# A change to a kernel

A Trainium2 kernel in raw Bass. Each change is traced through the code before it is run; then its result is given, and at the end why.

## The inputs

From the reference program:

~~~python
D_MODEL = 1024
BATCH = 1
SEQ = 1024
DEPTH = 1
DEC_BATCH = 8
DEC_SEQ = 8
PAST_LEN = 4096
PAGE_SIZE = 128
N_META = 16
MLA_HEADS = 8
MLA_Q_RANK = 256
MLA_KV_RANK = 128
MLA_NOPE = 64
MLA_ROPE = 32
MLA_V = 64
MLA_WIDTH = MLA_HEADS * MLA_V
MLA_SCALE = (MLA_NOPE + MLA_ROPE) ** -0.5
ROPE_THETA = 10000.0
Q_BLOCK = 128
HG_HEADS = 4
HG_DK = 128
HG_DV = 128
HG_WIDTH = HG_HEADS * HG_DV
HG_CHUNK = 64
N_EXPERTS = 64
TOP_K = 8
D_EXPERT = 256
D_SHARED = 256
ROUTED_SCALE = 2.5
MOE_BLOCK = 128
NORM_EPS = 1e-6
ALPHA = (2.0 * DEPTH) ** 0.25
BETA = (8.0 * DEPTH) ** -0.25
IN_SPLITS = (MLA_Q_RANK, MLA_KV_RANK, MLA_ROPE, HG_HEADS * HG_DK, HG_HEADS * HG_DK,
             HG_WIDTH, HG_WIDTH, D_MODEL, D_MODEL)
D_IN = MLA_Q_RANK + MLA_KV_RANK + MLA_ROPE + 2 * HG_HEADS * HG_DK + 2 * HG_WIDTH + 2 * D_MODEL
kernel_name = 'hybrid_mla_hgrn2_moe_step'
~~~

The reference program's inputs, by name, type and shape:

~~~text
x_prompt: float32 [1, 1024, 1024]
x_sample: float32 [8, 8, 1024]
cache_mla_ckv: float32 [1, 320, 128, 128]
cache_mla_krope: float32 [1, 320, 128, 32]
state_hgrn: float32 [1, 8, 4, 128, 128]
page_table: int32 [8, 32]
meta_tokens: float32 [16, 1024]
hg_lb_logits: float32 [2, 512]
w_in: float32 [1, 1024, 4512]
q_norm: float32 [1, 256]
kv_norm: float32 [1, 128]
w_uq: float32 [1, 256, 768]
w_uk: float32 [1, 128, 8, 64]
w_uv: float32 [1, 128, 8, 64]
hg_norm: float32 [1, 128]
w_br_mla: float32 [1, 512, 1024]
w_br_hg: float32 [1, 512, 1024]
w_out: float32 [1, 1024, 1024]
ln1_g: float32 [1, 1024]
ln1_b: float32 [1, 1024]
router_w: float32 [1, 1024, 64]
router_bias: float32 [1, 64]
w_exp_gate: float32 [1, 64, 1024, 256]
w_exp_up: float32 [1, 64, 1024, 256]
w_exp_down: float32 [1, 64, 256, 1024]
w_sh_gate: float32 [1, 1024, 256]
w_sh_up: float32 [1, 1024, 256]
w_sh_down: float32 [1, 256, 1024]
ln2_g: float32 [1, 1024]
ln2_b: float32 [1, 1024]
~~~

## The kernel

This version passes the check below. Parts that the changes do not touch are left out, as marked.

~~~python
import concourse.bass as bass
from concourse import mybir
from contextlib import ExitStack
import numpy as np
F32 = mybir.dt.float32
F32R = mybir.dt.float32r
BF16 = mybir.dt.bfloat16
I32 = mybir.dt.int32
ALU = mybir.AluOpType
ACT = mybir.ActivationFunctionType
AX = mybir.AxisListType
DM, SEQ, N_META, SAMPLES, NEW, PAST, PAGE = 1024, 1024, 16, 8, 8, 4096, 128
HEADS, NOPE, ROPE, VDIM, QRANK, CKV = 8, 64, 32, 64, 256, 128
HGH, HGD = 4, 128
# ... lines 15 to 27 left out
CH = T // NCH
# ... lines 29 to 48 left out
        self.tensor, self.words, self.at = tensor, words, 0
    def take(self, *shape):
        n = int(np.prod(shape))
        v = self.tensor[:, self.at:self.at + n]
        self.at += n
        assert self.at <= self.words, (self.at, self.words)
        if len(shape) == 2:
            v = v.rearrange("p (a b) -> p a b", a=shape[0])
        if len(shape) == 3:
            v = v.rearrange("p (a b c) -> p a b c", a=shape[0], b=shape[1])
        if len(shape) == 4:
            v = v.rearrange("p (a b c d) -> p a b c d", a=shape[0], b=shape[1], c=shape[2])
        return v
class Steps:
    def __init__(self, eng, sem):
        self.eng, self.sem, self.n = eng, sem, 0
# ... lines 65 to 68 left out
    def settle(self):
        self.eng.wait_ge(self.sem, self.n)
# ... lines 71 to 73 left out
def stage_latents(nc, S, I, O):
    arena, split, PS = S.arena, S.split, S.psum
    HI, LO = 0, 1
# ... lines 77 to 84 left out
    raw_kr = early.take(KD * 2 * ROPE)
# ... lines 86 to 90 left out
    ra, rb = early.take(CH), arena.take(CH)
    wq = arena.take(2, HEADS * (NOPE + 2 * ROPE))
    wnope, wrope, wswap = (wq[:, :, HEADS * a:HEADS * b] for a, b in ((0, NOPE), (NOPE, NOPE + ROPE), (NOPE + ROPE, NOPE + 2 * ROPE)))
    ukT = arena.take(HEADS, 128)
    gq, gkv = arena.take(2), arena.take(1)
    sem = S.sem
# ... lines 97 to 100 left out
    c_ready, kr_ready, rooted = sem("l_c"), sem("l_kr"), sem("l_rooted")
    dve_own = sem("l_dve")
    W_SMALL = 16 * 7
    row_banks = [(S.ckv_rows, CKV, 0, 4, 128), (S.ckv_rows, CKV, 4, 4, 128), (S.ckv_rows, CKV, 8, 1, LAST),
                 (S.kr_rows, ROPE, 0, 8, 128), (S.kr_rows, ROPE, 8, 1, LAST)]
    def queries(n):
        return [("rope", n, 0), ("ropes", n, 0), ("rope", n, 1), ("ropes", n, 1)] + [("qn", n, p) for p in range(4)]
# ... lines 108 to 114 left out
    place = {step: t for t, step in enumerate(order)}
    on_act = [step[0] in ("cq", "ckv", "qn", "uk", "lat", "rows") for step in order]
    def await_free(eng, t):
        eng.wait_ge(act_free if on_act[t] else dve_free, on_act[0:t + 1].count(on_act[t]))
    def bank(t):
        return PS[:, t % 8]
# ... lines 121 to 161 left out
    def _(pe):
        def split_product(t, n, g, out):
            pe.wait_ge(w_lo, g + 1)
            for k in range(KD):
                if g == 0 and k % QK == 0:
                    pe.wait_ge(x_lo, 4 * n + k // QK + 1)
                for j, (a, b) in enumerate(PRODUCTS):
# ... lines 169 to 171 left out
        def product(out, pairs):
            for j, (w, v) in enumerate(pairs):
                ins = pe.matmul(out, w, v, start=(j == 0), stop=(j == len(pairs) - 1))
            ins.then_inc(full, 1)
        for t, (kind, n, a) in enumerate(order):
            out = bank(t)[:, 0:CH]
# ... lines 178 to 181 left out
            elif kind == "kr":
                split_product(t, n, 3, out[0:2 * ROPE])
            elif kind == "nq":
# ... lines 185 to 187 left out
            elif kind == "nkv":
                await_free(pe, place["ckv", n, 0])
                product(out, [(ones, sq[:, n % 2, 2])])
            elif kind == "uk":
                pe.wait_ge(w_small, W_SMALL)
                pe.wait_ge(consts, 16)
                for h in range(4 * a, 4 * a + 4):
                    ins = pe.transpose(bank(t)[0:NOPE, 128 * (h % 4):128 * (h % 4 + 1)], S.wuk[:, NOPE * h:NOPE * (h + 1)], S.ident)
                ins.then_inc(full, 1)
            elif kind in ("qn", "rope", "ropes"):
                pe.wait_ge(c_ready, 3 * n + 2)
                w = {"qn": wnope, "rope": wrope, "ropes": wswap}[kind]
                product(out, [(w[:, j, 128 * a:128 * (a + 1)], cqT[:, j, cols(n)]) for j in range(2)])
            elif kind == "rows":
                pe.wait_ge(c_ready, 9)
                pe.wait_ge(kr_ready, NCH)
                dst, w, first, m, p = row_banks[a]
                src = S.ckvT if w == CKV else S.krT[0:ROPE]
                for i in range(first, first + m):
                    ins = pe.transpose(bank(t)[0:p, w * (i - first):w * (i - first + 1)], src[:, 128 * i:128 * i + p], S.ident[0:w, 0:w])
                ins.then_inc(full, 1)
            elif kind == "lat":
                await_free(pe, place["qn", NCH - 1, 2 * a + 1])
                await_free(pe, place["uk", 0, a])
                for h in range(4 * a, 4 * a + 4):
                    ins = pe.matmul(bank(t)[:, LAST * (h % 4):LAST * (h % 4 + 1)], ukT[0:NOPE, h], S.qh[0:NOPE, h, T - LAST:T],
# ... lines 214 to 216 left out
    def _(act):
        def round_x(q):
# ... lines 219 to 221 left out
            act.copy(x_part(q, HI), quarter(q)).then_inc(x_hi, 1)
        def round_w(g):
            act.wait_ge(w_in[g], 16)
            act.copy(w_part(g, HI), w_raw(g)).then_inc(w_hi, 1)
# ... lines 226 to 230 left out
        for t, (kind, n, a) in enumerate(order):
            out = bank(t)[:, 0:CH]
# ... lines 233 to 244 left out
            elif kind == "ckv":
# ... lines 246 to 250 left out
            elif kind == "uk":
                act.copy(ukT[0:NOPE, 4 * a:4 * a + 4].rearrange("p a b -> p (a b)"), bank(t)[0:NOPE]).then_inc(act_free, 1)
            elif kind == "qn":
                act.mul(S.qh[0:NOPE, 2 * a, cols(n)], out[0:NOPE], SCALE)
                act.mul(S.qh[0:NOPE, 2 * a + 1, cols(n)], out[NOPE:2 * NOPE], SCALE).then_inc(act_free, 1)
            elif kind == "lat":
                act.copy(S.qlat[:, 4 * a:4 * a + 4].rearrange("p h t -> p (h t)"), out[:, 0:4 * LAST]).then_inc(act_free, 1)
            elif kind == "rows":
                dst, w, first, m, p = row_banks[a]
                act.copy(dst[0:p, first:first + m], bank(t)[0:p, 0:w * m].rearrange("p (i c) -> p i c", c=w)).then_inc(act_free, 1)
    @block.vector
    def _(dve):
        own = Steps(dve, dve_own)
        def part_x(q):
            dve.wait_ge(x_hi, q + 1)
            dve.tensor_tensor(x_part(q, LO), quarter(q), x_part(q, HI).bitcast(F32), ALU.subtract).then_inc(x_lo, 1)
        def part_w(g):
            dve.wait_ge(w_hi, g + 1)
            dve.tensor_tensor(w_part(g, LO), w_raw(g), w_part(g, HI).bitcast(F32), ALU.subtract).then_inc(w_lo, 1)
# ... lines 270 to 277 left out
        for t, (kind, n, a) in enumerate(order):
            if on_act[t]:
                continue
            out = bank(t)[:, 0:CH]
            dve.wait_ge(full, t + 1)
            if kind == "kr":
# ... lines 284 to 286 left out
                own.did(dve.tensor_tensor(ra[0:ROPE], out[0:ROPE], cosT[0:ROPE, cols(n)], ALU.mult))
                dve.tensor_tensor(rb[0:ROPE], out[ROPE:2 * ROPE], sinT[ROPE:2 * ROPE, cols(n)], ALU.mult).then_inc(dve_free, 1)
                own.settle()
                await_free(dve, t)
                own.link(dve.tensor_tensor(S.krT[0:ROPE, cols(n)], ra[0:ROPE], rb[0:ROPE], ALU.add))
                dve.sem_inc(kr_ready, 1)
            elif kind == "nq":
                dve.tensor_scalar(rstd[:, 0], out, 1.0 / QRANK, EPS, ALU.mult, ALU.add).then_inc(dve_free, 1)
            elif kind == "nkv":
# ... lines 296 to 301 left out
            elif kind == "rope":
                dve.scalar_tensor_tensor(ra, out, SCALE, cosT[:, cols(n)], ALU.mult, ALU.mult).then_inc(dve_free, 1)
            elif kind == "ropes":
                dve.scalar_tensor_tensor(rb, out, SCALE, sinT[:, cols(n)], ALU.mult, ALU.mult).then_inc(dve_free, 1)
                await_free(dve, t)
                for j in range(4):
                    r = slice(ROPE * j, ROPE * (j + 1))
                    own.did(dve.tensor_tensor(S.qh[NOPE:NOPE + ROPE, 4 * a + j, cols(n)], ra[r], rb[r], ALU.add))
                own.settle()
    S.close(block)
def stage_prompt_attention(nc, S, I, O):
# ... lines 313 to 319 stand in the diff
    causal = arena.take(128)
# ... lines 321 to 327 stand in the diff
    o_full, o_copied, picked = sem("a_of"), sem("a_oc"), sem("a_pick")
    K = NOPE + ROPE
    at, last_in, waits_for, turn = [], [None] * 4, [], 0
    for w, (p, i, e) in enumerate(UNITS):
        n = 1 if i < 4 else 2
        at.append(turn % 4)
        waits_for.append(max((x for x in last_in[turn % 4:turn % 4 + n] if x is not None), default=None))
        for b in range(n):
            last_in[turn % 4 + b] = w
        turn += n
    number, engine_of = {}, {}
    def unit(name, engine):
# ... lines 340 to 346 stand in the diff
    for step in range(2, U + 4):
        if step >= U + 2:
# ... lines 349 to 357 stand in the diff
    def await_copy(eng, name):
        done = sum(1 for other, n in number.items() if n <= number[name] and engine_of[other] == engine_of[name])
        eng.wait_ge(copied_act if engine_of[name] == "A" else copied_dve, done)
    def await_bank(eng, name):
        if number[name] >= 3:
            await_copy(eng, next(other for other, n in number.items() if n == number[name] - 3))
    def span(w):
# ... lines 365 to 370 stand in the diff
        sp.dma_start(causal, I["c_causal"]).then_inc(setup, 16)
        v = lambda o: o.rearrange("a b t c -> (a b t) c")
        w = lambda o: o.rearrange("a s n c -> (a s n) c")
        full = 128 * (NT - 1)
        for dst, dsts, src in ((O[2], O[5], S.ckv_rows), (O[3], O[6], S.kr_rows)):
            sp.dma_start(v(dst)[0:full].rearrange("(i p) c -> p i c", p=128), src[:, 0:NT - 1]).then_inc(kv_out, 16)
            sp.dma_start(v(dst)[full:TP], src[0:TAIL, NT - 1]).then_inc(kv_out, 16)
            sp.dma_start(w(dsts), src[TAIL:LAST, NT - 1]).then_inc(kv_out, 16)
# ... lines 379 to 388 stand in the diff
                p, e = w // 2, w % 2
                c = TAIL + NEW * w
                own.link(pool.tensor_copy(S.qs_c[:, p, 64 * e:64 * (e + 1)].rearrange("p (h t) -> p h t", h=HEADS), S.qlat[:, :, c:c + NEW]))
            elif w == 8:
                own.link(pool.tensor_copy(S.qt_c.rearrange("p (h t) -> p h t", h=HEADS), S.qlat[:, :, 0:TAIL]))
            elif w < 17:
                h = w - 9
                own.link(pool.tensor_copy(S.qt_r[0:ROPE, TAIL * h:TAIL * (h + 1)], S.qh[NOPE:K, h, T - LAST:T - LAST + TAIL]))
            elif w < 49:
                h, p = (w - 17) // 4, (w - 17) % 4
                c = T - LAST + TAIL + 2 * NEW * p
                dst = S.qs_r[0:ROPE, p].rearrange("p (e h t) -> p e h t", e=2, h=HEADS)[:, :, h]
                own.link(pool.tensor_copy(dst, S.qh[NOPE:K, h, c:c + 2 * NEW].rearrange("p (e t) -> p e t", e=2)))
# ... lines 402 to 407 stand in the diff
            name = ("k", p, c)
            await_bank(pe, name)
            pe.matmul(PS[:, bank(name)], S.wuk[:, 128 * p:128 * (p + 1)], S.ckvT[:, 512 * c:512 * (c + 1)],
                      start=True, stop=True).then_inc(staged, 1)
        def value_rows(i):
            name = ("v", i)
            await_bank(pe, name)
            pe.matmul(PS[:, bank(name)], S.ckvT[:, 128 * i:128 * (i + 1)], S.wuv, start=True, stop=True).then_inc(staged, 1)
        def scores(w):
            p, i, e = UNITS[w]
            h = 2 * p + e
            if w % 16 == 0:
# ... lines 420 to 432 stand in the diff
            for c in parts(w):
                name = ("p", w, c)
                await_bank(pe, name)
                for j in range(4 * c, min(4 * c + 4, UNITS[w][1] + 1)):
                    ins = pe.transpose(PS[:, bank(name), 128 * (j % 4):128 * (j % 4 + 1)], probs[:, w % 4, 128 * j:128 * (j + 1)], S.ident)
                ins.then_inc(staged, 1)
        def values(m):
            p, i, _ = UNITS[2 * m]
            if m == 0:
                for t in range(QT):
                    await_copy(pe, ("v", t))
            if m:
                pe.wait_ge(o_copied, m)
            for e in range(2):
                for c in parts(2 * m + e):
                    await_copy(pe, ("p", 2 * m + e, c))
            for j in range(i + 1):
                for e in range(2):
                    h = 2 * p + e
                    ins = pe.matmul(PS[VDIM * e:VDIM * (e + 1), 6, 0:128], vr[:, j, VDIM * h:VDIM * (h + 1)],
                                    pT[:, (2 * m + e) % 4, 128 * j:128 * (j + 1)], start=(j == 0), stop=(j == i), skip_group_check=True)
# ... lines 454 to 465 stand in the diff
                w = step - 2
                turn_probs(w)
# ... lines 468 to 478 stand in the diff
        copy(vr[:, i], PS[:, bank(name)]).then_inc(done, 1)
    def take_probs(eng, copy, w, c, done):
        name = ("p", w, c)
        eng.wait_ge(staged, number[name] + 1)
        n = min(512, span(w) - 512 * c)
# ... lines 484 to 507 stand in the diff
            dve.wait_ge(exp_done, w + 1)
            dve.reciprocal(sums[:, w:w + 1], sums[:, w:w + 1]).then_inc(rinv_ready, 1)
            dve.wait_ge(rinv_ready, w + 1)
            dve.tensor_scalar(probs[:, w % 4, 0:span(w)], probs[:, w % 4, 0:span(w)], sums[:, w:w + 1], None, ALU.mult).then_inc(normed, 1)
        def take_out(m):
# ... lines 513 to 520 stand in the diff
                dve.wait_ge(s_full, step + 1)
                d = 128 * UNITS[step][1]
# ... lines 523 to 540 stand in the diff
    arena.at = mark
def stage_sample_attention(nc, S, I, O):
    arena, PS, sem = S.arena, S.psum, S.sem
    mark = arena.at
    GROUPS = PAST // 512
    PAIRS, HB = SAMPLES // 2, GROUPS // 2
    STEPS = 2 * PAIRS
    REST = LAST
    past_c = arena.take(2, 2 * GROUPS, 4 * CKV)
    past_r = arena.take(2, 2 * GROUPS, 4 * ROPE)
    probs = arena.take(2, 512 * HB)
    kT, krT = arena.take(2 * HB, 512), arena.take(2, 512)
# ... lines 553 to 555 left out
    oX = arena.take(HEADS, LAST)
    oP, oR, oC = arena.take(2, 128), arena.take(PAIRS, 128), arena.take(2, 128)
    smask_b, tmask_b = krT[:, 0, 0:PAIRS * REST // 2].bitcast(BF16), krT[:, 1, 0:TAIL // 2].bitcast(BF16)
# ... lines 559 to 564 left out
    index_ready, consts, pages_in, bf_ready, qr_ready = (sem("s_" + n) for n in ("index", "consts", "pages", "bf", "qr"))
# ... lines 566 to 569 left out
    turned, copied_act, copied_dve = sem("s_turn"), sem("s_cpa"), sem("s_cpd")
    pair_max, pair_w, pair_ready, m_full, m_done, own_s = (sem("s_" + n) for n in ("pm", "pw", "pr", "mf", "md", "own"))
    number, engine_of = {}, {}
    def unit(name, engine):
        number[name], engine_of[name] = len(number), engine
    for j in range(3):
        unit(("tail", j), "AD"[j % 2])
    unit(("rest",), "D")
    unit(("tail_o",), "D")
    def key_units(k):
        for j, name in enumerate([("kr", k, e) for e in range(2)] + [("kc", k, y, e) for y in range(HB) for e in range(2)]):
            unit(name, "DDADDADADA"[j])
    key_units(0)
    for k in range(STEPS + 1):
        if k:
            for y in range(HB):
                unit(("p", k - 1, y), "ADDA"[y])
        if k + 1 < STEPS:
            key_units(k + 1)
        if k in (4, 6):
            unit(("o", (k - 4) // 2), "D")
    unit(("o", 2), "D")
    unit(("o", 3), "D")
    def bank(name):
        return 4 + number[name] % 3
    def await_copy(eng, name):
        done = sum(1 for other, n in number.items() if n <= number[name] and engine_of[other] == engine_of[name])
        eng.wait_ge(copied_act if engine_of[name] == "A" else copied_dve, done)
    def await_bank(eng, name):
        if number[name] >= 3:
            await_copy(eng, next(other for other, n in number.items() if n == number[name] - 3))
    def take_unit(eng, copy, name, dst, src):
        eng.wait_ge(turned, number[name] + 1)
        copy(dst, src).then_inc(copied_act if engine_of[name] == "A" else copied_dve, 1)
    def take_keys(eng, copy, k, j):
        if j < 2:
            take_unit(eng, copy, ("kr", k, j), krT[:, j], PS[:, bank(("kr", k, j))])
        else:
            name = ("kc", k, (j - 2) // 2, j % 2)
            take_unit(eng, copy, name, kT[:, j - 2], PS[:, bank(name)])
    def take_probs(eng, copy, k, y):
        take_unit(eng, copy, ("p", k, y), pT[:, y], PS[:, bank(("p", k, y))])
    block = S.block()
    @block.sync
    def _(sp):
# ... lines 615 to 621 left out
        S.inputs_in = [S.keep(f"h_r{q}") for q in range(3)]
        for q, src in enumerate((I["w_rows"][:, 0:KD * 128], I["x_tiles"][0], I["w_rows"][:, KD * 128:2 * KD * 128])):
            sp.dma_start(S.raw[:, KD * 128 * q:KD * 128 * (q + 1)], src).then_inc(S.inputs_in[q], 16)
    @block.gpsimd
    def _(pool):
# ... lines 627 to 641 left out
        for y in range(HB):
            pool.tensor_copy(qr4[ROPE * y:ROPE * (y + 1)], S.qs_r[0:ROPE]).then_inc(qr_ready, 1)
# ... lines 644 to 648 left out
    def _(pe):
        def turn_keys(k):
            n, hf, s = k // 2, k % 2, (k // 2) % 2
            pe.wait_ge(past_in[s][hf], 64 * (n // 2 + 1))
            for e in range(2):
# ... lines 654 to 656 left out
                for r in range(4):
                    ins = pe.transpose(PS[:, bank(name), 128 * r:128 * (r + 1)], past_r[:, s, at + r], S.ident)
                ins.then_inc(turned, 1)
            for y in range(HB):
                for e in range(2):
                    name = ("kc", k, y, e)
                    await_bank(pe, name)
                    for r in range(4):
                        ins = pe.transpose(PS[:, bank(name), 128 * r:128 * (r + 1)],
                                           past_c[:, s, e * GROUPS + HB * hf + y, CKV * r:CKV * (r + 1)], S.ident)
                    ins.then_inc(turned, 1)
        def scores(k):
# ... lines 669 to 673 left out
            for e in range(2):
                for y in range(HB):
                    pe.matmul(PS[64 * e:64 * (e + 1), y], qr4[ROPE * y:ROPE * (y + 1), n, 64 * e:64 * (e + 1)],
                              krT[ROPE * y:ROPE * (y + 1), e], start=True, stop=False, skip_group_check=True)
# ... lines 678 to 684 left out
        def turn_probs(k):
            for y in range(HB):
# ... lines 687 to 689 left out
                for r in range(4):
                    ins = pe.transpose(PS[:, bank(name), 128 * r:128 * (r + 1)], probs[:, k % 2, 512 * y + 128 * r:512 * y + 128 * (r + 1)], S.ident)
# ... lines 692 to 706 left out
        def turn_out(n):
# ... lines 708 to 710 left out
            pe.transpose(PS[:, bank(name), 0:128], oC[:, n % 2], S.ident).then_inc(turned, 1)
        pe.wait_ge(bf_ready, 2)
# ... lines 713 to 717 left out
        for g in range(3):
            n = 512 if g < 2 else TAIL
            pe.matmul(PS[:, g, 0:n], S.qt_r[0:ROPE], S.krT[0:ROPE, 512 * g:512 * g + n], start=False, stop=g < 2)
        for n in range(PAIRS):
            pe.matmul(PS[:, 3, REST * n:REST * (n + 1)], S.qs_r[0:ROPE, n], S.krT[0:ROPE, T - REST:T], start=False, stop=False, skip_group_check=True)
# ... lines 723 to 725 left out
        for j in range(3):
            name = ("tail", j)
            for r in range(4 if j < 2 else 1):
                m = 128 if j < 2 else TAIL
                ins = pe.transpose(PS[0:m, bank(name), 128 * r:128 * (r + 1)], probs[:, 0, 512 * j + 128 * r:512 * j + 128 * r + m], S.ident)
# ... lines 731 to 733 left out
        for n in range(PAIRS):
            ins = pe.transpose(PS[0:REST, bank(("rest",)), 128 * n:128 * (n + 1)], pR[:, n], S.ident)
# ... lines 736 to 749 left out
        pe.transpose(PS[:, bank(("tail_o",)), 0:128], oP[:, 0], S.ident).then_inc(turned, 1)
# ... lines 751 to 819 left out
    def _(dve):
# ... lines 821 to 824 left out
        dve.tensor_copy(smask_b, smask).then_inc(bf_ready, 1)
        dve.tensor_copy(tmask_b, tmask).then_inc(bf_ready, 1)
# ... lines 827 to 850 left out
        def join(n):
# ... lines 852 to 861 left out
            if n >= 2:
                dve.wait_ge(turned, number[("o", n - 2)] + 1)
# ... lines 864 to 866 left out
        def take_out(n):
            name = ("o", n)
            dve.wait_ge(turned, number[name] + 1)
# ... lines 870 to 872 left out
            ins.then_inc(copied_dve, 1)
# ... lines 874 to 894 left out
    arena.at = mark
def stage_recurrence_inputs(nc, S, I, O):
    arena, split, PS, sem = S.arena, S.split, S.psum, S.sem
    HI, LO = 0, 1
# ... lines 899 to 912 left out
    number = {piece: q for q, piece in enumerate(pieces)}
# ... lines 914 to 941 left out
    def _(pe):
        for g in range(2):
            for i in range(NT):
# ... lines 945 to 948 left out
                if g == 0:
                    pe.wait_ge(parted, number["x", i] + 1)
                for k in range(KD):
                    p = 4 * g + k // 2
                    if i == 0 and k % 2 == 0:
                        pe.wait_ge(parted, number["w", p] + 1)
# ... lines 955 to 961 left out
        for g in range(GROUPS):
            pe.wait_ge(parted, number["w", 8 + g] + 1)
# ... lines 964 to 975 left out
    def _(act):
        def round_piece(*piece):
# ... lines 978 to 988 left out
            act.copy(part(piece, HI), loaded(piece)).then_inc(rounded, 1)
# ... lines 990 to 1021 left out
    def _(dve):
        own = Steps(dve, own_s)
        def part_piece(*piece):
            dve.wait_ge(rounded, number[piece] + 1)
            dve.tensor_tensor(part(piece, LO), loaded(piece), part(piece, HI).bitcast(F32), ALU.subtract).then_inc(parted, 1)
# ... lines 1027 to 1058 left out
def stage_recurrence(nc, S, I, O):
    arena, PS, sem = S.arena, S.psum, S.sem
# ... lines 1061 to 1066 left out
    Q, K = arena.take(4, HGH * 128), arena.take(4, HGH * 128)
# ... lines 1068 to 1070 left out
    A = arena.take(2, HGH, 128)
# ... lines 1072 to 1093 left out
    S.state_out, S.merge_in = state_out, [S.keep(f"m_r{j}") for j in range(3)]
# ... lines 1095 to 1113 left out
    def _(pool):
        pool.memset(state.rearrange("p h v -> p (h v)"), 0.0).then_inc(zeroed, 1)
        pool.memset(A.rearrange("p b h t -> p (b h t)"), 0.0).then_inc(zeroed, 1)
# ... lines 1117 to 1262 left out
    def _(act):
        def bring(c, n=128):
# ... lines 1265 to 1273 left out
            act.activation(h3(K[:, c % 4], n), S.hf[:, :, cols], ACT.Copy, bias=1.0, scale=-1.0).then_inc(in_ready, 1)
# ... lines 1275 to 1293 left out
        for p in range(PAIRS):
# ... lines 1295 to 1322 left out
            for b in range(2):
                act.wait_ge(lv_full[b], 8 * p + 8)
                act.copy(A[0:64, b, :, 64:128], PS[0:64, b, 0:256].rearrange("p (h t) -> p h t", h=HGH)).then_inc(seven_out, 1)
# ... lines 1326 to 1463 left out
    arena.at = mark
def stage_merge(nc, S, I, O):
    arena, split, PS, sem = S.arena, S.split, S.psum, S.sem
    HI, LO = 0, 1
# ... lines 1468 to 1479 left out
    S.wout_in = sem("m_wout")
# ... lines 1481 to 1485 left out
    number = {piece: q for q, piece in enumerate(pieces)}
# ... lines 1487 to 1531 left out
    def _(pe):
        def branch(u):
# ... lines 1534 to 1537 left out
            pe.wait_ge(parted, number["w" if u else "wb", u] + 1)
# ... lines 1539 to 1545 left out
        def gate(u):
            n, j = u // J, u % J
            pe.wait_ge(parted, number["w" if u else "wg", u] + 1)
            if u >= 4:
                pe.wait_ge(sig_ready, u - 3)
            for k in range(KD):
                if j == 0 and k % (KD // 2) == 0:
                    pe.wait_ge(parted, number["x", 2 * n + 2 * k // KD] + 1)
# ... lines 1554 to 1573 left out
    def _(act):
        def round_piece(*piece):
# ... lines 1576 to 1585 left out
            act.copy(part(piece, HI), loaded(piece)).then_inc(rounded, 1)
        def round_rows(n, e):
            if n:
                act.wait_ge(branch_full, J * n - 1 + e)
            act.copy(b[:, e, HI], rows_of(n, e)).then_inc(rows_hi, 1)
# ... lines 1591 to 1611 left out
    def _(dve):
        def part_piece(*piece):
            dve.wait_ge(rounded, number[piece] + 1)
            dve.tensor_tensor(part(piece, LO), loaded(piece), part(piece, HI).bitcast(F32), ALU.subtract).then_inc(parted, 1)
        def part_rows(n, e):
            dve.wait_ge(rows_hi, 2 * n + e + 1)
            dve.tensor_tensor(b[:, e, LO], rows_of(n, e), b[:, e, HI].bitcast(F32), ALU.subtract).then_inc(rows_lo, 1)
        def unit(u):
            n, j = u // J, u % J
            out = S.merged[:, j // 2, CH * n:CH * (n + 1)]
            dve.wait_ge(sig_ready, u + 1)
            dve.wait_ge(branch_full, u + 1)
            if j % 2 == 0:
                dve.tensor_tensor(out, sg[:, u % 2], branch_bank(u), ALU.mult).then_inc(gated, 1)
                dve.wait_ge(gated, u + 1)
                dve.tensor_copy(sg[:, u % 2, 0:1], sg[:, u % 2, 0:1]).then_inc(unit_done, 1)
            else:
                dve.tensor_tensor(sg[:, u % 2], sg[:, u % 2], branch_bank(u), ALU.mult).then_inc(gated, 1)
                dve.wait_ge(gated, u + 1)
                dve.tensor_tensor(out, out, sg[:, u % 2], ALU.add).then_inc(unit_done, 1)
# ... lines 1632 to 1658 left out
def stage_route(nc, S, I, O):
    arena, PS, sem = S.arena, S.psum, S.sem
# ... lines 1661 to 1665 left out
    bias, eoff, one, pid = arena.take(EXPERTS), arena.take(EXPERTS), arena.take(EXPERTS), arena.take(1)
# ... lines 1667 to 1676 left out
    before, before_b = arena.take(128), arena.take(64).bitcast(BF16)
# ... lines 1678 to 1681 left out
    w_in, c_in, bf_ready = sem("o_w"), sem("o_c"), sem("o_bf")
# ... lines 1683 to 1766 left out
    def _(pe):
        def mix(i):
# ... lines 1769 to 1776 left out
            for c in range(2):
                cut = slice(512 * c, 512 * (c + 1))
                for k in range(KS):
# ... lines 1780 to 1782 left out
                    bank = PS[0:r, 2 * (i % 2) + c]
# ... lines 1784 to 1821 left out
        for i in range(NT + 2):
# ... lines 1823 to 1835 left out
            if i == 2:
                pe.wait_ge(bf_ready, 2)
# ... lines 1838 to 1870 left out
    def copy_back(eng, g, i, copy):
        eng.wait_ge(t_full, 2 * i + g + 1)
# ... lines 1873 to 1905 left out
    def _(dve):
        own = Steps(dve, own_s)
        def part_rows(i):
            dve.wait_ge(m_rounded, i + 1)
            dve.tensor_tensor(m_lo[:, i % 2, :, 0:rows(i)], mixed(i), m_hi[:, i % 2, :, 0:rows(i)].bitcast(F32), ALU.subtract).then_inc(m_parted, 1)
        for k in range(KS):
            dve.wait_ge(w_rounded, k + 1)
            dve.tensor_tensor(w_lo[:, k], wout[:, k], w_hi[:, k].bitcast(F32), ALU.subtract).then_inc(w_parted, 1)
        part_rows(0)
        dve.wait_ge(c_in, 16 * 9)
        dve.tensor_copy(before_b, before).then_inc(bf_ready, 1)
        dve.memset(ones_b, 1.0).then_inc(bf_ready, 1)
# ... lines 1918 to 2023 left out
    arena.at = mark
# ... lines 2025 to 2034 left out
        at = T2 + 4 * DM
# ... lines 2036 to 2039 left out
        at = FREE + 5 * DM
# ... lines 2041 to 2053 left out
def stage_experts(nc, S, I, O):
    split, PS, sem, X = S.split, S.psum, S.sem, S.X
# ... lines 2056 to 2074 left out
    HI, LO = 0, 1
# ... lines 2076 to 2081 left out
    def parts(s, j):
        return wdr if j == DOWN else wr[:, s, j]
# ... lines 2084 to 2136 left out
        def scatter(s, turn, at, first=False):
# ... lines 2138 to 2148 left out
        def body(it, gathers, ends, first=False):
# ... lines 2150 to 2272 left out
    def _(act):
        last = last_pair(act)
        def round_weights(s, turn_, j):
            act.wait_ge(raw_in[j][s], 16 * (turn_ + 1))
            act.copy(parts(s, j)[:, HI], raw[s][j]).then_inc(rounded[j], 1)
        def round_half(s, turn_, r):
            act.wait_ge(xr_full, 2 * (2 * turn_ + s) + r + 1)
            act.copy(half(xr[:, HI], r), turned(r)).then_inc(xr_rounded, 1)
# ... lines 2281 to 2287 left out
        def round_h(s, turn_):
            act.wait_ge(hT_full, 2 * turn_ + s + 1)
            act.copy(hr[:, HI], hT()).then_inc(hr_rounded, 1)
# ... lines 2291 to 2335 left out
    def _(dve):
        last = last_pair(dve)
        def part_weights(s, turn_, j):
            dve.wait_ge(rounded[j], 2 * turn_ + s + 1)
            dve.tensor_tensor(parts(s, j)[:, LO], raw[s][j], parts(s, j)[:, HI].bitcast(F32), ALU.subtract).then_inc(parted[j], 1)
        def part_half(s, turn_, r):
            dve.wait_ge(xr_rounded, 2 * (2 * turn_ + s) + r + 1)
            dve.tensor_tensor(half(xr[:, LO], r), turned(r), half(xr[:, HI], r).bitcast(F32), ALU.subtract).then_inc(xr_parted[r], 1)
# ... lines 2344 to 2359 left out
        def part_h(s, turn_):
            dve.wait_ge(hr_rounded, 2 * turn_ + s + 1)
            dve.tensor_copy(hT_rest.rearrange("p f t -> p (f t)"), PS[:, HBANK, 2 * MAIN:2 * MAIN + 2 * REST])
            dve.tensor_tensor(hr[:, LO], hT(), hr[:, HI].bitcast(F32), ALU.subtract).then_inc(hr_parted, 1)
# ... lines 2364 to 2399 left out
def stage_out(nc, S, I, O):
    arena, PS, sem = S.arena, S.psum, S.sem
# ... lines 2402 to 2410 left out
    def _(sp):
        for i in range(NT):
            sp.dma_start(y[0:rows(i), i], S.y_dram[128 * i:128 * i + rows(i)]).then_inc(y_in[i], 16)
        for i in range(NT):
# ... lines 2415 to 2420 left out
            elif i < NT - 1:
                sp.dma_start(O[0][0, 128 * i - N_META:128 * (i + 1) - N_META], y[:, i]).then_inc(out, 16)
            else:
                sp.dma_start(O[0][0, SEQ - TAIL:SEQ], y[0:TAIL, i]).then_inc(out, 16)
# ... lines 2425 to 2478 left out
    arena.at = mark
class State:
    def __init__(self, nc, ctx):
        self.nc, self.ctx = nc, ctx
        self.base = Arena(ctx.enter_context(nc.sbuf_tensor("base", [128, BASE], F32)), BASE)
        self.psum = ctx.enter_context(nc.psum_tensor("banks", [128, 8, 512], F32))
        self.parts, self.free = [], ARENA
        ctx.callback(self.shut, 0)
        self.sems = []
    def sem(self, name):
        self.sems.append(self.nc.alloc_semaphore(name))
        return self.sems[-1]
    def keep(self, name):
        return self.nc.alloc_semaphore(name)
    def space(self, name, words=None, kind=F32):
        words = self.free if words is None else words
        self.free -= words
        part = ExitStack()
        arena = Arena(part.enter_context(self.nc.sbuf_tensor(name, [128, words], kind)), words)
        self.parts.append((part, words))
        return arena
    def shut(self, n):
        while len(self.parts) > n:
            part, words = self.parts.pop()
# ... lines 2503 to 2518 left out
def build(nc, I, O):
    with ExitStack() as ctx:
        S = State(nc, ctx)
        S.ident = S.base.take(128)
        S.ident_b = S.base.take(64).bitcast(BF16)
        S.blocks_i = S.base.take(2, 2 * EXPERTS).bitcast(I32)
        S.pairs_i = S.base.take(2).bitcast(I32)
        mla = S.space("mla", 4 * T).tensor
        S.mlaT = mla[:, :].rearrange("p (a t) -> p a t", a=4)
        S.early = mla[:, :]
        S.raw = S.space("raw", RAW).tensor[:, :]
        a = S.space("keys", HEADS * VDIM + 2 * T + NT * CKV + 10 * 128)
        S.wuv = a.take(HEADS * VDIM)
        S.ckvT, S.krT = a.take(T), a.take(T)
        S.ckv_rows = a.take(NT, CKV)
        S.qs_c, S.qs_r = a.take(4, 128), a.take(4, 128)
        S.qt_c, S.qt_r = a.take(128), a.take(128)
        a = S.space("queries", HEADS * (T + LAST + NOPE) + NT * ROPE)
        S.qh = a.take(HEADS, T)
        S.qlat = a.take(HEADS, LAST)
        S.wuk = a.take(HEADS * NOPE)
        S.kr_rows = a.take(NT, ROPE)
        S.split = S.space("latents_split", 4 * KD * CH + 6 * KD * 128 + 4 * KD * ROPE, F32R)
# ... lines 2542 to 2547 stand in the diff
        S.arena = S.space("sample")
        stage_sample_attention(nc, S, I, O)
        S.recycle()
        S.shut(2)
        hq = S.space("hq", HGH * T).tensor
        S.hq = hq[:, :].rearrange("p (h t) -> p h t", h=HGH)
        hg = S.space("hg", HGH * T + NT * 1024 + 512)
        S.hf = hg.take(HGH, T)
        S.hrows = hg.take(NT, 1024)
        S.gain_b = hg.take(512)
        S.split = S.space("inputs_split", 2 * KD * T + 8 * KD * 128, F32R)
        S.arena = S.space("inputs_rest")
        stage_recurrence_inputs(nc, S, I, O)
        S.shut(4)
        S.arena = S.space("recurrence")
        stage_recurrence(nc, S, I, O)
        S.shut(3)
        S.table = nc.dram_tensor("slot_table", [SLOTS, 2], I32).ap()
        S.x1_dram = nc.dram_tensor("x1_rows", [T, DM], F32).ap()
        S.y_dram = nc.dram_tensor("y_rows", [T, DM], F32).ap()
        mix = S.space("mix", KD * T + KD * DM)
        S.merged = mix.take(KD, T)
        S.wout = mix.take(KD, DM)
        S.split = S.space("merge_split", 2 * KD * CH + 16 * CH + 6 * (KD + 4) * 128, F32R)
        S.arena = S.space("merge_rest")
        stage_merge(nc, S, I, O)
        S.shut(4)
        S.split = S.space("mix_split", MIX_SPLIT * (2 * DM + 4 * 128), F32R)
        a = S.arena = S.space("route")
        S.xT = a.take(KD, T)
        x1 = a.take(NT - 3, DM)
        S.x1 = [S.raw[:, DM * i:DM * (i + 1)] if i < 3 else x1[:, i - 3] for i in range(NT)]
        S.x_pair, S.gain_bias = (mla[:, 2 * DM * j:2 * DM * (j + 1)].rearrange("p (a n) -> p a n", a=2) for j in range(2))
        S.w_shared = hq[:, 0:2 * KD * DEXP].rearrange("p (j k n) -> p j k n", j=2, k=KD)
        S.X = ExpertBuffers(S, mla, hq, mix.tensor)
# ... lines 2583 to 2585 left out
        S.split = S.space("split", SPLIT, F32R)
        stage_experts(nc, S, I, O)
        S.shut(0)
        S.arena = S.space("out")
        stage_out(nc, S, I, O)
def constants():
    half = ROPE // 2
# ... lines 2593 to 2625 left out
OUTS = [(1, SEQ, DM), (SAMPLES, NEW, DM), (1, 1, TP, CKV), (1, 1, TP, ROPE), (1, 1, HGH, HGD, HGD),
        (1, SAMPLES, NEW, CKV), (1, SAMPLES, NEW, ROPE), (1, SAMPLES, HGH, HGD, HGD)]
def kernel(**inputs):
# ... lines 2629 to 2631 left out
    arrays, I = {}, {}
# ... lines 2633 to 2639 left out
    inputs["cache_mla_krope"] = kr.reshape(-1, 8, 4, 4, ROPE).transpose(0, 1, 3, 2, 4).reshape(kr.shape)
    def slabs(w):
        return w.reshape(-1, 128, w.shape[1]).transpose(1, 0, 2)
    def flat(*parts):
        return np.concatenate([p.reshape(128, -1) for p in parts], 1)
# ... lines 2645 to 2652 left out
    h = ROPE // 2
    kr = w[:, C_KR:C_KR + ROPE]
# ... lines 2655 to 2658 left out
    uq = inputs["w_uq"][0].reshape(QRANK, HEADS, NOPE + ROPE)
    parts = [uq[:, :, 0:NOPE], uq[:, :, NOPE:], np.concatenate([uq[:, :, NOPE + h:], uq[:, :, NOPE:NOPE + h]], 2)]
    inputs["w_uq"] = flat(slabs(np.concatenate([p.reshape(QRANK, -1) for p in parts], 1)))
# ... lines 2662 to 2669 left out
        I[name] = nc.dram_tensor(f"in_{name}", a.shape, mybir.dt.from_np(a.dtype), kind="ExternalInput").ap()
    O = [nc.dram_tensor(f"out_{i}", s, F32, kind="ExternalOutput").ap() for i, s in enumerate(OUTS)]
# ... lines 2672 to 2674 left out
~~~

## The check

Each version is built for the chip and then run in the instruction-level simulator with its race detector on. The run must end, and the outputs must be finite and agree with the reference within bounds. A version can fail by a data race, a semaphore race, a deadlock, NaN or inf, wrong values, a read of memory that it has not written, or a refusal by the build. The simulator fills memory that was never written with NaN and refuses most reads of bytes that still belong to an earlier tile. The race detector takes semaphore waits and drains, with what follows from them, as order. Queue order serves between TensorE's matmuls and transposes, except in the row-tile case below; on another engine it does not order a compute instruction's write after an earlier compute instruction's read, whatever the distance. It also counts as data races, when nothing orders them, two engines on one PSUM bank and 32-partition quadrant, reads included; two matmuls from different row tiles of one tiling mode into one bank and quadrant; and two Pool instructions in which different Q7 cores both read or both write the same 16 partitions, the cores being counted from each operand's start partition. A wait on an engine's compute instruction covers its earlier compute instructions. Most reads of SBUF or PSUM bytes last written under another tensor's name are refused, padding included.

## Change 1, to the kernel above

~~~diff
--- before.py
+++ after.py
@@ -313,7 +313,10 @@
     arena, PS, sem = S.arena, S.psum, S.sem
     mark = arena.at
     QT = NT - 1
-    kh = arena.take(HEADS, 128 * QT)
+    HI, LO = 0, 1
+    SLOTS_H = 4
+    k2 = S.split.take(2, SLOTS_H, 128 * QT)
+    q2 = S.split.take(2, SLOTS_H, 128 * QT)
     vr = arena.take(QT, HEADS * VDIM)
     probs = arena.take(4, 128 * QT)
     pT = arena.take(4, 128 * QT)
@@ -321,7 +324,9 @@
     UNITS = [(p, i, e) for p in range(HEADS // 2) for i in (7, 0, 6, 1, 5, 2, 4, 3) for e in range(2)]
     U = len(UNITS)
     sums, nmax = arena.take(U), arena.take(U)
-    setup, bf_ready, kr_ready, kv_out = sem("a_setup"), sem("a_bf"), sem("a_kr"), sem("a_out")
+    setup, bf_ready, kv_out = sem("a_setup"), sem("a_bf"), sem("a_out")
+    kr_hi, kr_lo, rope_act, rope_dve, rope_pool = (sem("a_" + n) for n in ("krh", "krl", "ra", "rd", "rp"))
+    k_hi, q_hi, q_lo = sem("a_kh"), sem("a_qh"), sem("a_ql")
     s_full, max_ready, exp_done, rinv_ready, normed = sem("a_s"), sem("a_max"), sem("a_e"), sem("a_ri"), sem("a_nm")
     staged, copied_act, copied_dve = sem("a_st"), sem("a_cpa"), sem("a_cpd")
     masked = sem("a_mk")
@@ -340,7 +345,7 @@
         number[name], engine_of[name] = len(number), engine
     def parts(w):
         return range(2 if UNITS[w][1] >= 4 else 1)
-    unit(("k", 0, 0), "A")
+    unit(("k", 0, 0), "D")
     unit(("k", 0, 1), "D")
     for i in range(QT):
         unit(("v", i), "DA"[i % 2])
@@ -349,9 +354,9 @@
             continue
         w = step - 2
         for c in parts(w):
-            unit(("p", w, c), "A" if c == 0 else "DA"[w % 2])
+            unit(("p", w, c), "A")
         if w % 16 == 8 and w + 8 < U:
-            unit(("k", w // 16 + 1, 0), "A")
+            unit(("k", w // 16 + 1, 0), "D")
             unit(("k", w // 16 + 1, 1), "D")
     def bank(name):
         return (4, 5, 7)[number[name] % 3]
@@ -365,6 +370,14 @@
         return 128 * (UNITS[w][1] + 1)
     def scores_of(w):
         return PS[:, at[w]:at[w] + len(parts(w))].rearrange("p b c -> p (b c)")[:, 0:span(w)]
+    def rope(s, h):
+        return k2[NOPE:K, s, h]
+    def rope_part(s):
+        return k2[0:ROPE, s, SLOTS_H - 1]
+    def key_part(s, h, c):
+        return k2[0:NOPE, s, h % SLOTS_H, 512 * c:512 * (c + 1)]
+    def query_part(s, h):
+        return q2[0:K, s, h % SLOTS_H]
     block = S.block()
     @block.sync
     def _(sp):
@@ -379,10 +392,16 @@
         sp.wait_ge(kv_out, 6 * 16)
     @block.gpsimd
     def _(pool):
-        for h in range(2, HEADS):
-            pool.wait_ge(kr_ready, h)
-            pool.tensor_copy(kh[NOPE:K, h], S.krT[0:ROPE, 0:128 * QT]).then_inc(kr_ready, 1)
-        pool.wait_ge(kr_ready, HEADS)
+        def part_queries(h):
+            pool.wait_ge(q_hi, h + 1)
+            pool.tensor_tensor(query_part(LO, h), S.qh[0:K, h, 0:128 * QT], query_part(HI, h).bitcast(F32), ALU.subtract).then_inc(q_lo, 1)
+        part_queries(0)
+        part_queries(1)
+        pool.wait_ge(kr_hi, 1)
+        pool.wait_ge(kr_lo, 1)
+        for h in range(2, SLOTS_H):
+            for s in (HI, LO):
+                pool.tensor_copy(rope(s, h), rope_part(s).bitcast(F32)).then_inc(rope_pool, 1)
         own = Steps(pool, picked)
         def pick(w):
             if w < 8:
@@ -402,6 +421,8 @@
         for w in range(U):
             pool.wait_ge(rinv_ready, w + 1)
             pick(w)
+            if w % 16 in (11, 13) and w // 16 + 1 < HEADS // 2:
+                part_queries(2 * (w // 16 + 1) + (w % 16 - 11) // 2)
     @block.tensor
     def _(pe):
         def keys(p, c):
@@ -420,13 +441,19 @@
                 await_copy(pe, ("k", p, 0))
                 await_copy(pe, ("k", p, 1))
             if w % 16 < 2:
-                pe.wait_ge(kr_ready, h + 1)
+                pe.wait_ge(q_lo, h + 1)
+            if w < 2:
+                pe.wait_ge(rope_act, h + 1)
+                pe.wait_ge(rope_dve, h + 1)
+            elif 16 <= w < 18:
+                pe.wait_ge(rope_pool, 2 * (h - 1))
             if waits_for[w] is not None:
                 pe.wait_ge(exp_done, waits_for[w] + 1)
             for c in parts(w):
                 n = min(512, span(w) - 512 * c)
-                ins = pe.matmul(PS[:, at[w] + c, 0:n], S.qh[0:K, h, 128 * i:128 * (i + 1)], kh[0:K, h, 512 * c:512 * c + n],
-                                start=True, stop=True)
+                for j, (a, b) in enumerate(((HI, HI), (HI, LO), (LO, HI))):
+                    ins = pe.matmul(PS[:, at[w] + c, 0:n], q2[0:K, a, h % SLOTS_H, 128 * i:128 * (i + 1)],
+                                    k2[0:K, b, h % SLOTS_H, 512 * c:512 * c + n], start=(j == 0), stop=(j == 2))
             ins.then_inc(s_full, 1)
         def turn_probs(w):
             pe.wait_ge(normed, w + 1)
@@ -454,12 +481,11 @@
             ins.then_inc(o_full, 1)
         for c in range(2):
             keys(0, c)
+        for i in range(QT):
+            value_rows(i)
         for step in range(U + 4):
             if step < U:
                 scores(step)
-            if step == 1:
-                for i in range(QT):
-                    value_rows(i)
             if step >= 5 and step % 2:
                 values((step - 5) // 2)
             if 2 <= step < U + 2:
@@ -468,11 +494,6 @@
                 if w % 16 == 8 and w + 8 < U:
                     for c in range(2):
                         keys(w // 16 + 1, c)
-    def take_keys(eng, copy, p, c):
-        name = ("k", p, c)
-        eng.wait_ge(staged, number[name] + 1)
-        copy(kh[0:NOPE, 2 * p, 512 * c:512 * (c + 1)], PS[0:NOPE, bank(name)])
-        copy(kh[0:NOPE, 2 * p + 1, 512 * c:512 * (c + 1)], PS[NOPE:2 * NOPE, bank(name)]).then_inc(copied_act if c == 0 else copied_dve, 1)
     def take_values(eng, copy, i, done):
         name = ("v", i)
         eng.wait_ge(staged, number[name] + 1)
@@ -484,24 +505,40 @@
         copy(pT[:, w % 4, 512 * c:512 * c + n], PS[:, bank(name), 0:n]).then_inc(done, 1)
     @block.scalar
     def _(act):
-        act.copy(kh[NOPE:K, 0], S.krT[0:ROPE, 0:128 * QT]).then_inc(kr_ready, 1)
-        act.copy(kh[NOPE:K, 1], S.krT[0:ROPE, 0:128 * QT]).then_inc(kr_ready, 1)
-        take_keys(act, act.copy, 0, 0)
+        def round_keys(p, c):
+            name = ("k", p, c)
+            act.wait_ge(staged, number[name] + 1)
+            for e in range(2):
+                act.copy(key_part(HI, 2 * p + e, c), PS[NOPE * e:NOPE * (e + 1), bank(name)]).then_inc(k_hi, 1)
+        def round_queries(h):
+            act.copy(query_part(HI, h), S.qh[0:K, h, 0:128 * QT]).then_inc(q_hi, 1)
+        act.copy(rope_part(HI), S.krT[0:ROPE, 0:128 * QT]).then_inc(kr_hi, 1)
+        round_keys(0, 0)
+        round_queries(0)
+        round_keys(0, 1)
+        round_queries(1)
+        act.wait_ge(kr_hi, 1)
+        for h in range(2):
+            act.copy(rope(HI, h), rope_part(HI).bitcast(F32)).then_inc(rope_act, 1)
+        for i in range(1, QT, 2):
+            take_values(act, act.copy, i, copied_act)
         for step in range(U + 4):
             if step < U:
                 act.wait_ge(max_ready, step + 1)
                 act.activation(probs[:, step % 4, 0:span(step)], scores_of(step), ACT.Exp, bias=nmax[:, step:step + 1],
                                accum_out=sums[:, step:step + 1]).then_inc(exp_done, 1)
-            if step == 1:
-                for i in range(1, QT, 2):
-                    take_values(act, act.copy, i, copied_act)
             if 2 <= step < U + 2:
                 w = step - 2
                 for c in parts(w):
-                    if engine_of[("p", w, c)] == "A":
-                        take_probs(act, act.copy, w, c, copied_act)
+                    take_probs(act, act.copy, w, c, copied_act)
                 if w % 16 == 8 and w + 8 < U:
-                    take_keys(act, act.copy, w // 16 + 1, 0)
+                    if w == 8:
+                        act.wait_ge(rope_dve, 2)
+                        act.wait_ge(rope_pool, 2 * (SLOTS_H - 2))
+                    for c in range(2):
+                        round_keys(w // 16 + 1, c)
+                if w % 16 in (10, 12) and w // 16 + 1 < HEADS // 2:
+                    round_queries(2 * (w // 16 + 1) + (w % 16 - 10) // 2)
     @block.vector
     def _(dve):
         def invert(w):
@@ -513,8 +550,23 @@
             p, i, _ = UNITS[2 * m]
             dve.wait_ge(o_full, m + 1)
             dve.tensor_copy(S.mlaT[:, p, 128 * i:128 * (i + 1)], PS[:, 6, 0:128]).then_inc(o_copied, 1)
+        def part_keys(p, c):
+            name = ("k", p, c)
+            for e in range(2):
+                dve.wait_ge(k_hi, 4 * p + 2 * c + e + 1)
+                ins = dve.tensor_tensor(key_part(LO, 2 * p + e, c), PS[NOPE * e:NOPE * (e + 1), bank(name)],
+                                        key_part(HI, 2 * p + e, c).bitcast(F32), ALU.subtract)
+            ins.then_inc(copied_dve, 1)
         dve.tensor_copy(S.ident_b, S.ident).then_inc(bf_ready, 1)
-        take_keys(dve, dve.tensor_copy, 0, 1)
+        dve.wait_ge(kr_hi, 1)
+        dve.tensor_tensor(rope_part(LO), S.krT[0:ROPE, 0:128 * QT], rope_part(HI).bitcast(F32), ALU.subtract).then_inc(kr_lo, 1)
+        part_keys(0, 0)
+        part_keys(0, 1)
+        dve.wait_ge(kr_lo, 1)
+        for h in range(2):
+            dve.tensor_copy(rope(LO, h), rope_part(LO).bitcast(F32)).then_inc(rope_dve, 1)
+        for i in range(0, QT, 2):
+            take_values(dve, dve.tensor_copy, i, copied_dve)
         dve.wait_ge(setup, 16)
         for step in range(U + 4):
             if step < U:
@@ -523,18 +575,13 @@
                 dve.tensor_tensor(scores_of(step)[:, d:d + 128], scores_of(step)[:, d:d + 128], causal, ALU.add).then_inc(masked, 1)
                 dve.wait_ge(masked, step + 1)
                 dve.tensor_reduce(nmax[:, step:step + 1], scores_of(step), AX.X, ALU.max, negate=True).then_inc(max_ready, 1)
-            if step == 1:
-                for i in range(0, QT, 2):
-                    take_values(dve, dve.tensor_copy, i, copied_dve)
             if 1 <= step < U + 1:
                 invert(step - 1)
             if 2 <= step < U + 2:
                 w = step - 2
-                for c in parts(w):
-                    if engine_of[("p", w, c)] == "D":
-                        take_probs(dve, dve.tensor_copy, w, c, copied_dve)
                 if w % 16 == 8 and w + 8 < U:
-                    take_keys(dve, dve.tensor_copy, w // 16 + 1, 1)
+                    for c in range(2):
+                        part_keys(w // 16 + 1, c)
             if step >= 5 and step % 2:
                 take_out((step - 5) // 2)
     S.close(block)
@@ -2542,6 +2589,7 @@
         S.arena = S.space("latents_rest")
         stage_latents(nc, S, I, O)
         S.shut(4)
+        S.split = S.space("prompt_split", 16 * SEQ, F32R)
         S.arena = S.space("prompt")
         stage_prompt_attention(nc, S, I, O)
         S.shut(3)
~~~

### Trace

1. Hunks in order.
- 313: `kh` goes; `k2` and `q2`, each [128, 2, 4, 1024], come from `S.split`.
- 321: `kr_ready` goes; `kr_hi`, `kr_lo`, `rope_*`, `k_hi`, `q_hi`, `q_lo` arrive.
- 340, 349: all `("k", p, c)` units become "D"; all `("p", w, c)` units become "A".
- 365: views `rope`, `rope_part` (k2[0:32, s, 3]), `key_part`, `query_part`.
- 379, 402: Pool subtracts for q LO and copies rope into slots 2 and 3.
- 420: new waits in `scores`; three float32r matmuls per part.
- 454, 468: `value_rows` moves ahead of the loop; `take_keys` goes.
- 484: ScalarE rounds keys, queries and rope to HI.
- 513, 523: VectorE forms key LO from PSUM and rope LO.
- 2542: `prompt_split`, 16·SEQ words of F32R.

2. Space. `k2` and `q2` take 2·(2·4·1024) = 16384 words, equal to `16 * SEQ`, so the `take` assert holds. `kh` (8192 words) leaves, so the net growth is 8192 words, 32 KiB per partition. ARENA, T and RAW are left out; the total cannot be formed. `S.shut(3)` after the stage pops every part above three, the new one included.

3. Numbering. k(0,0)=0, k(0,1)=1, v0..v7=2..9, with banks (4,5,7)[n%3]. PE now issues keys, values, then scores, which follows the numbers. VectorE increments `copied_dve` for k00, k01, v0, v2, v4, v6; ScalarE increments `copied_act` for v1, v3, v5, v7 and then the p units. Both follow the order that `await_copy` counts. v1 (number 3) waits for k00 with copied_dve≥1, which needs k_hi≥2, which needs staged≥1. No cycle forms.

4. The key bank, first trip. ScalarE `round_keys(0, 0)` issues two copies from bank 4: e=0 reads `PS[0:64, 4]` and raises k_hi to 1; e=1 reads `PS[64:128, 4]` and raises it to 2. VectorE `part_keys(0, 0)` e=0 waits k_hi≥1 and reads `PS[0:64, 4]`, quadrants 0 and 1, while ScalarE e=1 may be reading quadrants 2 and 3. Do two engines meet on one bank and quadrant? The Trainium skill, "PSUM — Partial Sum Buffer", states that different quadrants of one bank may be accessed together. VectorE e=1 waits k_hi≥2, after ScalarE's read of 64:128. For p=3, c=1 the waits are 15 and 16, and ScalarE makes 4·4 = 16 increments. Bank reuse waits on `copied_dve`, which follows k_hi≥…+2. This closes.

5. Operand partitions. `part_keys` has one PSUM input and one SBUF input; for e=1 the PSUM input starts at 64 and the SBUF one at 0. The Trainium skill, "VectorE: DVE Perf Modes", compares start partitions among SBUF inputs only, and there is one. The rope subtract reads `S.krT[0:32]` and `rope_part(HI)`, both at partition 0. Pool's `part_queries` reads and writes 0:96 on all three operands.

6. Staging in slot 3. `rope_part(s)` is k2[0:32, s, 3], which `key_part(s, 3, c)` (0:64) later overwrites for head 3. Readers of HI staging: VectorE subtract, ScalarE copies, Pool copies. ScalarE at w==8 waits rope_dve≥2 and rope_pool≥4 before `round_keys(1, c)`; rope_dve follows the subtract through `kr_lo`. ScalarE's own reads (rope_act): PE waits rope_act≥2 at w=1, then s_full, max_ready, and ScalarE waits max_ready≥2 at step 1. Readers of LO staging: VectorE's own copies and Pool; `part_keys(1, c)` waits k_hi≥5, which follows ScalarE's waits on both. The overwrite is ordered.

7. Pool's rope copies:
`pool.tensor_copy(rope(s, h), rope_part(s).bitcast(F32)).then_inc(rope_pool, 1)` for (h,s) = (2,HI), (2,LO), (3,HI), (3,LO), with no wait between them. The removed code had `pool.wait_ge(kr_ready, h)` before every copy. Do different cores read or write the same 16 partitions? All four copies read starting at partition 0, 32 partitions, so cores 0 and 1 read 0:16 and 16:32 each time; all write starting at 64, so cores 0 and 1 write 64:80 and 80:96 each time. Among the four the cores agree. Their destinations are disjoint bytes, and sources (0:32) do not overlap the destinations (64:96).

8. Neighbours of those copies. Just before stands `part_queries(1)`, which writes `q2[0:96, LO, 1]` from partition 0: cores 4 and 5 write partitions 64:96, and it increments `q_lo` to 2. The next Pool waits are `kr_hi≥1` and `kr_lo≥1`. `kr_hi` comes from ScalarE's first instruction and `kr_lo` from VectorE's subtract; neither follows `q_lo`. The first rope copy then writes partitions 64:96 counted from start 64, so cores 0 and 1. Different cores write the same 16-partition groups in two Pool instructions that no semaphore orders. The check names exactly this case as a race. The removed serialising waits and `pool.wait_ge(kr_ready, HEADS)` show the earlier code guarded Pool neighbours, though there copies and picks differed in reads or writes in the same way. Whether the rule also needs overlapping bytes is not stated; the bytes here lie in `q2` and `k2` and are disjoint.

9. Copies against the first pick. `pick(0)` follows rinv_ready≥1, which does not cover rope_pool (PE waits for it only at w=16, 17). Picks w<8 write 0:128 from partition 0, so cores 4 and 5 write 64:96 in `S.qs_c`, while the unfinished rope copies write 64:96 through cores 0 and 1. The removed `pool.wait_ge(kr_ready, HEADS)` ordered precisely this pair of disjoint-byte accesses, which suggests the rule goes by partitions. It is gone, and nothing replaces it. A second race of the same kind.

10. Later `part_queries` at w=11, 13: reads `S.qh[0:96]` from 0, so core 4 reads 64:80. The following pick w=12 reads `S.qh[64:96]` from 64 through cores 0 and 1, waiting only on rinv_ready≥13, which does not cover q_lo≥3 (PE waits that at w=16). Different cores read the same partitions of the same tensor without order: a third case. `Steps.link` is left out.

11. Slot reuse of queries: head 4 overwrites slot 0 at w=26, after max_ready≥29 on ScalarE, which follows s_full for units 0..15. PE waits q_lo≥h+1 at w%16<2; the last, h=7 at w=49, matches 2+6 = 8 increments. These counts agree.

12. Dtype. Pool writes float32r destinations from F32 views; the Trainium skill does not say whether GpSimd may do so, so a refusal stays possible but does not follow from the printed lines.

13. Weighing. PSUM sharing, numbering, staging overwrite and semaphore counts close. The Pool waits that kept different Q7 cores apart are removed, and steps 8 to 10 give unordered Pool pairs on partitions 64:96 on every schedule, the first being `part_queries(1)` against the first rope copy. The forecast is a data race.

Verdict before the run: it fails with a data race (chance of passing: 17 in 100).

### Result

The version failed with a data race.

~~~text
RaceCondition: Serialization hazard (Pool instruction with Q7 core 4 writing SBUF partitions 64-79 then Pool instruction with Q7 core 0 writing SBUF partitions 64-79): the earlier instruction is Pool instruction #15 and engine Pool is only synchronized with Pool instructions through #12 when the current instruction issues; two Q7 cores both reading, or both writing, the same 16 SBUF partitions at the same time can corrupt data and hang the Pool engine (seen on trn2 hardware). Make the Pool engine wait for the earlier instruction's completion before it issues the current one.
Earlier instruction:
I-891 :  PL TensorTensor wait:S[a_qh]>=2 out=[dt.float32r@prompt_split_set+13312:[[16384, 96], [1, 1024]]] in=[dt.float32@queries_set+1104:[[10272, 96], [1, 1024]], dt.float32@prompt_split_set+9216:[[16384, 96], [1, 1024]]] op=AluOpType.subtract  update:S[a_ql]++1
Current instruction:
I-894 :  PL TensorCopy wait:S[a_krl]>=1 out=[dt.float32r@prompt_split_set+1050624:[[16384, 32], [1, 1024]]] in=[dt.float32@prompt_split_set+3072:[[16384, 32], [1, 1024]]]  update:S[a_rp]++1
~~~

## Trying a fix

Step 8 found it: Pool #15, I-891, is `part_queries(1)`; I-894 is the first rope copy, and Pool is synchronized only through #12. Own-completion waits on `q_lo` and `rope_pool` must separate them; placed in `part_queries` and after the copies, they also cover steps 9 and 10.

~~~diff
--- before.py
+++ after.py
@@ -396,4 +396,5 @@
             pool.wait_ge(q_hi, h + 1)
             pool.tensor_tensor(query_part(LO, h), S.qh[0:K, h, 0:128 * QT], query_part(HI, h).bitcast(F32), ALU.subtract).then_inc(q_lo, 1)
+            pool.wait_ge(q_lo, h + 1)
         part_queries(0)
         part_queries(1)
@@ -403,4 +404,5 @@
             for s in (HI, LO):
                 pool.tensor_copy(rope(s, h), rope_part(s).bitcast(F32)).then_inc(rope_pool, 1)
+        pool.wait_ge(rope_pool, 2 * (SLOTS_H - 2))
         own = Steps(pool, picked)
         def pick(w):
~~~

Heads are parted in the order 0 to 7, so `q_lo` reaches `h + 1` with each subtract; the four rope copies bring `rope_pool` to 4. Both waits count only instructions already issued, so no cycle arises, and no space is added. The picks are likely separated by `own.link`, whose body is left out. A second fault hidden behind the first, elsewhere in the split, remains the main risk. Chance of passing: 80 in 100.

The patched version passed the check.

The run confirms that both waits together clear the check; neither was run alone, and the patched version was not run on a chip. They cure the fault: each waits for Pool's own completion before operands start elsewhere. The `q_lo` wait alone orders the reported pair, and it orders the later subtracts before the picks that follow them. The `rope_pool` wait orders the rope copies before `pick(0)`; it does not separate the reported pair, as the text before the diff has it. The `q_lo` wait also orders `part_queries(0)` before `part_queries(1)`, whose operands share a start and needed no order. What the forecast says of `own.link` is a guess at left-out lines.

## Why change 1 failed

The check's rule decides: two Pool instructions without order between them may not have different cores reading, or writing, the same 16 partitions, even in disjoint bytes. The reported pair is new: no Pool subtract stood before the rope copies in the old code, so no removed wait had guarded it. Of the removed waits, `pool.wait_ge(kr_ready, HEADS)` kept the copies from the picks, the pair of step 9; the waits `pool.wait_ge(kr_ready, h)` stood before copies whose cores agree with each other. The message says that such a pair can corrupt data and hang the Pool engine, seen on trn2 hardware. Queue order does not prevent it, because consecutive Pool instructions are no barrier between the Q7 cores.

The trace in hindsight. Step 8 decided it and named the reported pair. Its doubt over overlapping bytes is settled: disjoint bytes still race. Steps 9 and 10 hold as well: `rinv_ready` covers neither the four rope copies before `pick(0)` nor the subtract before `pick(12)`. The patched version orders both pairs, though no run reported either of them.

The doubts of steps 2 and 12, over space and over float32r on Pool, are settled by the run: the patched version builds and passes with both.

To carry over. When Pool instructions are added or their waits removed, count the cores of each operand from its start partition, and check that any two Pool instructions, adjacent or not, in which different cores both read or both write the same 16 partitions are ordered by a completion wait, direct or through another engine, or by a drain, even where the bytes are disjoint.
